# A change to a kernel

A Trainium2 kernel in Tile. Each change is traced through the code before it is run; then its result is given, and at the end why.

## The inputs

From the reference program:

~~~python
D_MODEL = 1024
BATCH = 1
SEQ = 256
DEPTH = 2
CTX_LEN = 256
GRID_W = 64
N_EVEN = (DEPTH + 1) // 2
N_ODD = DEPTH // 2
N_MOD = 9
D_FF = 2816
EPS = 1e-6
DA_HEADS = 4
DA_HD = 64
DA_VD = 2 * DA_HD
ML_HEADS = 4
ML_QK = 64
ML_V = 128
ML_CONV = 3
GLA_HEADS = 4
GLA_K = 128
GLA_V = 256
GLA_RANK = 16
GLA_TAU = 16.0
CHUNK = 64
Q_BLOCK = 128
ROPE_BASE = 10000.0
ROPE_AXIS = DA_HD // 2
EVEN_SPLITS = (DA_HEADS * 2 * DA_HD, DA_HEADS * 2 * DA_HD, DA_HEADS * DA_VD,
               2 * ML_HEADS * ML_QK, ML_HEADS * ML_V, ML_HEADS * ML_V, 4 * ML_HEADS)
EVEN_IN = sum(EVEN_SPLITS)
ODD_SPLITS = (GLA_HEADS * GLA_K, GLA_HEADS * GLA_K, GLA_HEADS * GLA_V, GLA_HEADS * GLA_V, 2 * GLA_RANK)
ODD_IN = sum(ODD_SPLITS)
_first_inputs = first_inputs
_narrow_inputs = first_inputs
N_MIXERS = 3
ROPE_THETA = 10000.0
LN_EPS = 1e-5
RMS_EPS = 1e-6
D_FF_2 = 4 * D_MODEL
MLA_HEADS = 8
MLA_Q_RANK = 512
MLA_KV_RANK = 256
MLA_NOPE = 128
MLA_ROPE = 64
MLA_V = 128
NA_HEADS = 16
def setup_inputs(seed=0):
    out = dict(first_inputs(seed))
    for name, value in second_inputs(seed + 1).items():
        if name != "x":
            out[name + "_2"] = value
    return out
def setup_inputs(seed=0):
    import zlib
    import numpy as np
    out = dict(_drawn_inputs(seed))
    spreads = {}
    factors = {'mlstm_conv_b': 3.464,
     'mlstm_norm_g': 3.177,
     'mla_q_norm_2': 8.0,
     'mla_kv_norm_2': 8.0,
     'na_b_qkv_2': 8.0,
     'na_rpb_2': 8.0}
    for name, (base, spread) in spreads.items():
        noise = np.random.default_rng([zlib.crc32(name.encode()), seed]).standard_normal(out[name].shape)
        drawn = base * np.exp(spread * noise) if base else spread * noise
        out[name] = jnp.asarray(drawn.astype(out[name].dtype))
    for name, factor in factors.items():
        out[name] = (out[name] * factor).astype(out[name].dtype)
    return out
~~~

## The kernel

This version passes the check below. Parts that the changes do not touch are left out, as marked.

~~~python
import math
from contextlib import ExitStack
import numpy as np
import concourse.bacc as bacc
import concourse.bass as bass
import concourse.tile as tile
from concourse import mybir
from concourse.bass_utils import run_bass_kernel_spmd
F32 = mybir.dt.float32
F32R = mybir.dt.float32r
I32 = mybir.dt.int32
BF16 = mybir.dt.bfloat16
AF = mybir.ActivationFunctionType
ALU = mybir.AluOpType
AX = mybir.AxisListType
D = 1024
KT = 8
T = 512
FF = 2816
HT = 22
EPS = 1e-6
LN_EPS = 1e-5
LAM_INIT = 0.8 - 0.6 * math.exp(-0.3 * 0)
ALPHA = (2.0 * 2) ** 0.25
CH = 1024
ORDERED = (mybir.EngineType.PE, mybir.EngineType.DVE, mybir.EngineType.Activation)
RAW_BUFS = 5
HL_BUFS = 4
SLOT = 2064
# ... lines 30 to 37 stand in the diff
SEGS = (slice(0, 256), slice(256, 512))
VEC = {}
def _layout_vecs():
    n = 0
    for name, w in (("norm_g", 48), ("ada_b", 144), ("ada_b_2", 96), ("final_g", 8), ("ln1_g", 16), ("ln1_b", 16),
                    ("ln2_g", 16), ("ln2_b", 16), ("diff_g", 1), ("ml_g", 4), ("gla_g", 2), ("conv_w", 12),
                    ("conv_b", 4), ("gate_b", 1), ("q_norm", 4), ("kv_norm", 2), ("b_qk", 16), ("c", 16)):
        VEC[name] = slice(n, n + w)
        n += w
    return n
NVEC = _layout_vecs()
W_KINDS = ("w", "w0", "w1", "wa")
RAW_ONLY = ("ada1", "ada2", "na_bias")
class Unit:
    def __init__(self, keys, start, post):
        self.keys, self.start, self.post = keys, start, post
def build(nc, tc, ctx, A, stop=None):
    const = ctx.enter_context(tc.tile_pool(name="const", bufs=1))
    wraw = ctx.enter_context(tc.tile_pool(name="wraw", bufs=RAW_BUFS))
    whl = ctx.enter_context(tc.tile_pool(name="whl", bufs=HL_BUFS))
    slots = ctx.enter_context(tc.tile_pool(name="slots", bufs=N_SLOTS))
    tmp = ctx.enter_context(tc.tile_pool(name="tmp", bufs=TMP_BUFS))
    tiny = ctx.enter_context(tc.tile_pool(name="tiny", bufs=96))
    tiny32 = ctx.enter_context(tc.tile_pool(name="tiny32", bufs=6))
    psum = ctx.enter_context(tc.tile_pool(name="psum", bufs=8, space=bass.MemoryType.PSUM))
    V, ACT, PE, G = nc.vector, nc.scalar, nc.tensor, nc.gpsimd
    FULL, CTX, X = slice(0, 512), slice(0, 256), slice(256, 512)
    def slot(dt=F32):
        return slots.tile([128, SLOT], dt, tag="slot", name="slot")
    def tt():
        return tmp.tile([128, TMP], F32, tag="t", name="t")
    def small(w):
        if w > 4:
            return tiny32.tile([128, 32], F32, tag="tiny32", name="tiny32")[:, 0:w]
        return tiny.tile([128, 4], F32, tag="tiny", name="tiny")[:, 0:w]
    def bank():
        return psum.tile([128, 512], F32, tag="p", name="p")
    def f32(ap):
        return ap.bitcast(F32)
    vec = const.tile([128, NVEC], F32, name="vec")
    cst = const.tile([128, 640], F32, name="cst")
    xT = const.tile([128, KT, T], F32, name="xT")
    ones = const.tile([128, 128], F32, name="ones")
    mean4 = const.tile([128, 128], F32, name="mean4")
    sB = const.tile([128, 2, 1024], F32, name="sB")
    ident = cst[:, 0:128]
    cosT = cst[:, 128:384]
    sinT = cst[:, 384:640]
    def v(name, i=0, w=None):
        s = VEC[name]
        return vec[:, s.start + i: s.start + i + (w or 1)]
    V.memset(ones, 1.0)
    V.memset(mean4, 1.0 / 512)
    NM = (72, 72, 48, 48)
    mods = [const.tile([128, n, 2], F32, name=f"mod{i}") for i, n in enumerate(NM)]
    def silu_s():
        ACT.activation(out=sB, in_=sB, func=AF.Silu)
    def load_s(b):
        nc.sync.dma_start(out=sB, in_=A["c_rep"][b])
        if b:
            silu_s()
    items = []
    def do(fn, *args):
        items.append(("do", fn, args))
    def in_order(fn):
        n = len(items)
        fn()
        new = items[n:]
        del items[n:]
        start = []
        do(lambda: start.append(len(nc.cur_bb.bb.instructions)))
        items.extend(new)
        def chain():
            last = {}
            for i in nc.cur_bb.bb.instructions[start[0]:]:
                if i.engine in ORDERED:
                    if i.engine in last:
                        tc.add_manual_dep(i, last[i.engine].name, mybir.DependencyInfo(
                            mybir.DependencyClass.NoSync, mybir.DependencyReason.DATA), reason="order")
                    last[i.engine] = i
# ... lines 118 to 131 left out
    def run_items():
# ... lines 133 to 145 left out
        def split_hi():
            key = ws[st["split"]]
            raw, n, _ = chunks[key]
# ... lines 149 to 214 left out
    class HL:
        def __init__(self, n, given=None):
# ... lines 217 to 222 left out
            else:
                self.s, self.o = [[slot(F32R) for _ in range((n + 3) // 4)] for _ in range(2)], (0, 0)
# ... lines 225 to 239 left out
    def run_units(units, seg, hooks=None):
# ... lines 241 to 249 left out
        for k in range(kt):
            for u, outs in work:
                for _, f in outs:
# ... lines 253 to 256 left out
        for u, outs in work:
            u.post(seg, *[ps for ps, _ in outs])
# ... lines 259 to 268 left out
    def pieces(units, seg):
        n = seg.stop - seg.start
        work = []
        def piece(k):
# ... lines 273 to 276 left out
            for _, _, f in work:
                f(k)
            if k == units[0].kt - 1:
                for u, ps, _ in work:
# ... lines 281 to 295 left out
    def ada(n):
        for _ in range(n):
# ... lines 298 to 316 left out
            acc = Acc()
            for k in range(8):
                acc.add(xT[:, k, :], FULL, square=True)
            sel = self.sel = small(2)
            V.tensor_tensor(sel, ident[:, 0:2], ident[:, 32:34], ALU.add)
            for j in range(2, 4):
                V.tensor_tensor(sel, sel, ident[:, 32 * j:32 * j + 2], ALU.add)
            self.r = rms_stats(acc, FULL, D, EPS)
            self.last[1] = V.memset(self.s0[:, 0, 4:5], 0.0).ins
        def spread(self):
            bc = rms_spread(self.r, FULL)
            for s in range(2):
                self.norm.bc[s] = bc[:, SEGS[s]]
        def ada(self, q):
            ps = bank()
            for h in range(2):
                raw = self.raws[q, h]
                for j in range(4):
                    PE.matmul(ps[32 * j:32 * j + 32, :], self.s0[:, 4 * h + j, :], raw[:, j * 512:(j + 1) * 512], start=h == 0,
                              stop=h == 1, tile_position=(0, 32 * j))
            sb = self.sb = tt()
            i = ACT.activation(out=sb[:, 0:512], in_=ps, func=AF.Copy)
            self.last[0] = i.ins
        def ada2(self, q):
            sb = self.sb
            if q == 0:
                R["h"] = HL(8)
                self.spread()
            tp = bank()
            for i in range(4):
                PE.matmul(tp[:, 2 * i:2 * i + 2], sb[:, i * 128:(i + 1) * 128], self.sel, start=True, stop=True)
            for i, m in enumerate(self.norm.m):
                b = v("ada_b", m * 8 + 2 * q, 2).unsqueeze(2).broadcast_to([128, 2, 2])
                V.tensor_tensor(mod(0, m)[:, 2 * q:2 * q + 2, :], tp[:, 4 * i:4 * i + 4].rearrange("p (k r) -> p k r", r=2), b, ALU.add)
            a = mod(0, self.norm.m[1])[:, 2 * q:2 * q + 2, :]
            V.scalar_tensor_tensor(a, a, 1.0, self.norm.g[:, 2 * q:2 * q + 2].unsqueeze(2).broadcast_to([128, 2, 2]), ALU.add, ALU.mult)
            for s in range(2):
                self.last = list(self.norm.apply(s, (2 * q, 2 * q + 1)))
        def split(self, fn):
            with tc.issue_after(self.last[0]), tc.issue_after(self.last[1]):
                fn()
        def matmuls(self, q):
            u = self.units[q // 2]
            ps = bank()
            self.work.append([ps, u.start[q % 2](FULL, ps), 0])
            for w in self.work:
                for k in range(w[2], 2 * q + 2):
                    w[1](k)
                w[2] = 2 * q + 2
        def end(self):
            for i, u in enumerate(self.units):
                u.post(FULL, *[w[0] for w in self.work[2 * i:2 * i + 2]])
        def program(self):
            do(self.begin)
            for q in range(4):
                do(self.ada, q)
                items.append(("w0", self.units[q // 2].keys[q % 2]))
                do(self.ada2, q)
                do(self.matmuls, q)
            do(self.end)
            for u in self.units:
                free(u)
            do(self.split, silu_s)
    def mod(li, m):
        return mods[li][:, m * 8:m * 8 + 8, :]
    def bias_mod(li, m):
        b = v("ada_b" if li < 2 else "ada_b_2", (li % 2) * NM[li] + m * 8, 8).unsqueeze(2).broadcast_to([128, 8, 2])
        V.tensor_tensor(mod(li, m), mod(li, m), b, ALU.add)
    def shift_mod(li, m):
        bias_mod(li, m)
    def scale_mod(li, m, g):
        bias_mod(li, m)
        a = mod(li, m)
        if g is None:
            V.tensor_scalar(a, a, 1.0, None, ALU.add)
        else:
            V.scalar_tensor_tensor(a, a, 1.0, g.unsqueeze(2).broadcast_to([128, 8, 2]), ALU.add, ALU.mult)
    def gate_mod(li, m, f):
        bias_mod(li, m)
        if f != 1.0:
# ... lines 397 to 407 stand in the diff
            self.n = {0: 0, 256: 0}
        def add(self, src, seg, square=False):
            a = self.t[:, seg]
            first = self.n[seg.start] == 0
            for q in range(seg.start, seg.stop, 256):
                self.n[q] += 1
            if first:
                if square:
                    ACT.activation(out=a, in_=src, func=AF.Square)
                else:
                    ACT.activation(out=a, in_=src, func=AF.Copy)
            elif square:
                sq = tt()
                ACT.activation(out=sq[:, seg], in_=src, func=AF.Square)
                V.tensor_tensor(a, a, sq[:, seg], ALU.add)
            else:
                V.tensor_tensor(a, a, src, ALU.add)
    def tok_sums(ps, o, acc, seg):
        w = (seg.stop - seg.start) // 128
        for j in range(w):
            PE.matmul(ps[:, o + j:o + j + 1], acc.t[:, seg.start + j * 128:seg.start + (j + 1) * 128], ones[:, 0:1], start=True,
                      stop=True)
    def spread(bc, o, r, w):
        dg = tt()
        for j in range(w):
            i = V.tensor_scalar(dg[:, j * 128:(j + 1) * 128], ident, r[:, j:j + 1], None, ALU.mult)
        PE.matmul(bc[:, o:o + w * 128], ones, dg[:, 0:w * 128], start=True, stop=True)
        R["after"] = i.ins
    def rms_stats(acc, seg, n, eps):
        w = (seg.stop - seg.start) // 128
        ps = bank()
        tok_sums(ps, 0, acc, seg)
        r, va = small(w), small(w)
        V.tensor_scalar(va, ps[:, 0:w], 1.0 / n, eps, ALU.mult, ALU.add)
        rsqrt_newton(r, va, w)
        return r
    def rms_spread(r, seg):
        bc = bank()
        spread(bc, 0, r, (seg.stop - seg.start) // 128)
        return bc
    def split_act(src, hi, lo, eng=None):
        ACT.activation(out=hi, in_=src, func=AF.Copy)
        (eng or V).tensor_tensor(lo, src, f32(hi), ALU.subtract)
    class AdaNorm:
        def __init__(self, li, shift, scale, g):
            self.li, self.m, self.g = li, (shift, scale), g
            self.r, self.bc = {}, {}
        def begin(self):
            shift_mod(self.li, self.m[0])
            scale_mod(self.li, self.m[1], self.g)
            R["h"] = HL(8)
        def stats(self, s):
            self.r[s] = rms_stats(R["acc"], SEGS[s], D, EPS)
        def spread(self, s):
            self.bc[s] = rms_spread(self.r[s], SEGS[s])
        def apply(self, s, ks):
            seg, h = SEGS[s], R["h"]
            for k in ks:
                a, b = mod(self.li, self.m[1])[:, k, s:s + 1], mod(self.li, self.m[0])[:, k, s:s + 1]
                t = tt()[:, 0:256]
                V.scalar_tensor_tensor(t, xT[:, k, seg], a, self.bc[s][:, 0:256], ALU.mult, ALU.mult)
                i = ACT.activation(out=h.at(0, k, seg), in_=t, func=AF.Identity, bias=b)
                j = V.scalar_tensor_tensor(h.at(1, k, seg), t, b, f32(h.at(0, k, seg)), ALU.add, ALU.subtract)
            return i.ins, j.ins
    class FinalNorm:
        def __init__(self, li):
            self.li = li
        def begin(self):
            shift_mod(self.li, 0)
            scale_mod(self.li, 1, None)
            R["h"] = HL(8)
            modulate(R["h"], self.li, 0, 1, 0, range(8))
        def stats(self, s):
            self.r = rms_stats(R["acc"], SEGS[s], D, EPS)
        def spread(self, s):
            self.bc = rms_spread(self.r, SEGS[s])
        def apply(self, s, ks):
            for k in ks:
                x = xT[:, k, SEGS[s]]
                V.scalar_tensor_tensor(x, x, v("final_g", k), self.bc[:, 0:256], ALU.mult, ALU.mult)
                modulate(R["h"], self.li, 0, 1, s, [k])
    def modulate(h, li, shift, scale, s, ks):
        seg = SEGS[s]
        for k in ks:
# ... lines 492 to 496 left out
            (V if k % 2 else G).tensor_tensor(h.at(1, k, seg), t, f32(h.at(0, k, seg)), ALU.subtract)
    class LayerNorm:
# ... lines 499 to 514 left out
        def stats(self, s):
# ... lines 516 to 519 left out
            sm, va, t = small(2), small(2), small(2)
            V.tensor_scalar(sm, ps[:, 0:2], -1.0 / D, None, ALU.mult)
            V.tensor_scalar(va, ps[:, 2:4], 1.0 / D, LN_EPS, ALU.mult, ALU.add)
            V.tensor_tensor(t, sm, sm, ALU.mult)
            V.tensor_tensor(va, va, t, ALU.subtract)
            r = small(2)
            rsqrt_newton(r, va, 2)
# ... lines 527 to 533 left out
        def apply(self, s, ks):
            seg, bc = SEGS[s], self.bc[s]
            for k in ks:
# ... lines 537 to 541 left out
                if self.li is not None:
# ... lines 543 to 546 left out
                    (V if k % 2 else G).tensor_tensor(h.at(1, k, seg), t, f32(h.at(0, k, seg)), ALU.subtract)
# ... lines 548 to 586 left out
    def run_entries(units, hooks):
# ... lines 588 to 602 left out
        def context():
            for u in units:
                outs[u] = [bank() for _ in u.start]
# ... lines 606 to 613 left out
    def boundary(exits, norm, entries, e_segs, n_segs):
# ... lines 615 to 626 left out
        if two:
# ... lines 628 to 631 left out
            hooks[0] = {EX[0]: [soon(norm.stats, 0)]}
            hooks[EX[1]] = {EX[2]: [soon(norm.spread, 0), apply(0, range(0, 8 if entries else 3))]}
            for i, u in enumerate(exits):
                do(run_units, [u], X, hooks[i])
                free(u)
                if i >= EX[1]:
                    items.extend(("wa", k) for k in keys[1 if i == EX[1] else i + 1:i + 2])
# ... lines 639 to 650 left out
        if tuple(n_segs) == (0, 1):
            run_entries(entries, {EN[0]: [soon(norm.stats, 1)], EN[1]: [soon(norm.spread, 1), apply(1, range(8))]})
# ... lines 653 to 713 left out
    def rope(ps, dst, seg):
# ... lines 715 to 717 left out
        if seg.stop == 512:
            p = ps[:, 256 - o:512 - o]
            t = tt()
            sh, t1 = t[:, 0:256], t[:, 256:512]
            V.stream_shuffle(sh, p, [(i + 16) % 32 for i in range(32)])
            V.tensor_tensor(t1, p, cosT, ALU.mult)
            G.tensor_tensor(sh, sh, sinT, ALU.mult)
            V.tensor_tensor(dst[:, X], t1, sh, ALU.add)
# ... lines 726 to 749 left out
    def pieces_B(keys, act, post):
        outs = []
        def piece(i):
            p, c = divmod(i, 8)
            if c == 0:
                outs[:] = [bank()[:, 0:256] for _ in range(2)]
# ... lines 756 to 770 left out
    class Even:
# ... lines 772 to 794 left out
        def conv_post(self, t, seg, ps):
# ... lines 796 to 800 left out
            G.memset(pad[:, :, 0:1], 0.0)
            G.memset(pad[:, :, 257:258], 0.0)
# ... lines 803 to 809 left out
        def gates(self):
            E = self.E
            gz = E["gz"]
            ab, lf, rm, beta, dr, mt = [tt()[:, 0:512] for _ in range(6)]
# ... lines 814 to 818 left out
            G.memset(rm[0:64], 1.0)
            G.memset(rm[0:32].rearrange("p (b t) -> p b t", b=4)[:, :, 0:1], 0.0)
            G.memset(rm[32:64].rearrange("p (b t) -> p b t", b=4)[:, :, 127:128], 0.0)
            G.memset(dr[0:64], 0.0)
# ... lines 823 to 875 left out
        def v_post(self, name, c):
            E = self.E
            def post(t, ps):
                if name not in E:
                    E[name] = slot()
                    if name == "mv":
                        G.memset(E[name][:, 0:2064].rearrange("p (t h e) -> p t h e", t=4, h=4)[:, :, :, 128:129], 1.0)
# ... lines 883 to 944 left out
        def ml_weights(self, hd, d):
# ... lines 946 to 953 left out
            if True:
                t2 = tt()
                place = [sc[:, d * 1024:d * 1024 + 512], sc[:, d * 1024 + 512:d * 1024 + 1024], t2[:, 0:256], t2[:, 256:512]]
                pd = {}
                for o, b in enumerate(self.BO[d]):
                    blocks = sorted(self.BO[d][o:])
                    at = {tb_: place[o][:, i * 128:i * 128 + 128] for i, tb_ in enumerate(blocks)}
                    for e in range(4 - o):
# ... lines 962 to 965 left out
                        if e == 0:
# ... lines 967 to 969 left out
                            G.affine_select(dm, dm, pattern=[[sg, 128]], compare_op=ALU.is_ge, fill=0.0, base=0,
# ... lines 971 to 1063 left out
        def merge_stats(self, which, hd):
            E = self.E
            va, rs = small(4), small(4)
            V.tensor_scalar(va, E[which][:, 4 * hd:4 * hd + 4], 1.0 / 128, EPS, ALU.mult, ALU.add)
            rsqrt_newton(rs, va, 4)
# ... lines 1069 to 1110 left out
        def middle(self):
# ... lines 1112 to 1141 left out
            def more(n):
                for _ in range(n):
# ... lines 1144 to 1180 left out
    class Odd:
# ... lines 1182 to 1194 left out
        def lr_post(self, seg, ps):
# ... lines 1196 to 1205 left out
            G.memset(O["lr"][32:33, seg], 1.0)
# ... lines 1207 to 1308 left out
        def scores(self, u):
# ... lines 1310 to 1322 left out
            G.affine_select(a2, a2, pattern=[[0, 2], [sg, 128]], compare_op=ALU.is_ge, fill=0.0, base=0, channel_multiplier=-sg)
            O["at", u] = at
        def outs(self, u):
# ... lines 1326 to 1340 left out
            for c in range(2):
                mc = [m for m in mm if m[0] == c]
                for i, (_, l, r) in enumerate(mc):
# ... lines 1344 to 1352 left out
        def merge_stats(self, hd):
            O = self.O
            va, rs = small(2), small(2)
            V.tensor_scalar(va, O["os"][:, 2 * hd:2 * hd + 2], 1.0 / 256, EPS, ALU.mult, ALU.add)
            rsqrt_newton(rs, va, 2)
# ... lines 1358 to 1448 left out
    def pipeline(units, stages, before=lambda step: None):
# ... lines 1450 to 1906 left out
~~~

## The check

Each version is built for the chip and then run in the instruction-level simulator with its race detector on. The run must end, and the outputs must be finite and agree with the reference within bounds. A version can fail by a data race, a semaphore race, a deadlock, NaN or inf, wrong values, a read of memory that it has not written, or a refusal by the build. The simulator fills memory that was never written with NaN and refuses most reads of bytes that still belong to an earlier tile. Tile gives a tile its slot at its first write; tiles of one tag take their slots in the order in which the code first writes them, while other ready work may be reordered; a deadlock over slots is found when the kernel is built.

## Change 1, to the kernel above

~~~diff
--- before.py
+++ after.py
@@ -30,8 +30,8 @@
 N_SLOTS = 12
 TMP = 516
 AHEAD = 300
-EX = (6,2,2)
-EN = (2,6)
+EX = (6, 2, 1)
+EN = (2, 7)
 TMP_BUFS = 9
 GROUPS = (6, 8, 8)
 NEG = -1e30
@@ -397,11 +397,10 @@
             V.tensor_scalar(mod(li, m), mod(li, m), f, None, ALU.mult)
     def rsqrt_newton(out, va, w):
         t1, t2 = small(w), small(w)
-        V.tensor_scalar(out.bitcast(I32), va.bitcast(I32), -0.5, 1597463007.0, ALU.mult, ALU.add)
-        for _ in range(3):
-            V.tensor_tensor(t1, out, out, ALU.mult)
-            V.scalar_tensor_tensor(t2, t1, -0.5, va, ALU.mult, ALU.mult)
-            V.scalar_tensor_tensor(out, t2, 1.5, out, ALU.add, ALU.mult)
+        G.tensor_scalar(out, va, -0.5, None, ALU.pow)
+        V.tensor_tensor(t1, out, out, ALU.mult)
+        V.scalar_tensor_tensor(t2, t1, -0.5, va, ALU.mult, ALU.mult)
+        V.scalar_tensor_tensor(out, t2, 1.5, out, ALU.add, ALU.mult)
     class Acc:
         def __init__(self):
             self.t = tt()
~~~

### Trace

1. The hunks, in order.
   - Hunk 1: `EX` goes from `(6,2,2)` to `(6, 2, 1)`, and `EN` from `(2,6)` to `(2, 7)`. These index the hook dictionaries in `boundary`. No tile, tag or shape is named.
   - Hunk 2: in `rsqrt_newton` the integer seed `V.tensor_scalar(out.bitcast(I32), ...)` becomes `G.tensor_scalar(out, va, -0.5, None, ALU.pow)`. The three Newton rounds become one. The tiles are `out`, `va`, `t1` and `t2`, all from `small(w)`.

2. Hunk 1, `EX[2]`. The printed hook entries are `hooks[0] = {EX[0]: [soon(norm.stats, 0)]}` and `hooks[EX[1]] = {EX[2]: [soon(norm.spread, 0), apply(0, ...)]}`. `EX[0]` and `EX[1]` are unchanged, so stats stays on exit unit 0 at key 6, and spread and apply stay on unit 2, at key 1 instead of 2. Can spread now come before `self.r[s]` exists? `for i, u in enumerate(exits)` emits unit 0, unit 1 and unit 2 in turn, so unit 0 key 6 precedes unit 2 key 1 by all of unit 1. `self.r[0]` is set in `stats` before `self.bc[0]` is built from it. Closed by that loop order.

3. Can key 1 fail to fire? `run_units` runs `for k in range(kt)`, and key 2 was reached in the passing code. If keys are compared with that `k`, any loop reaching 2 also reaches 1. The comparison itself is in left-out lines. Does one step earlier need more storage? Spread through `rms_spread` takes one `bank()` and one `tt()`; the apply takes one `tt()` per k. The same unit's output banks are live at k=1 as at k=2, so the peak in that unit is unchanged.

4. Hunk 1, `EN[1]`. `run_entries(entries, {EN[0]: [soon(norm.stats, 1)], EN[1]: [soon(norm.spread, 1), apply(1, range(8))]})` now has keys 2 and 7. Stats at 2 still precedes spread at 7, so `self.r[1]` is set before its read. Is 7 a key that is reached? The entries consume `R["h"] = HL(8)`, with eight k tiles, 0 to 7; a loop over those has 7 as its last trip. The loop body that looks keys up is in the left-out lines 588 to 602, so this cannot be checked further. If 7 is visited, the writes of `h.at(0, k, X)` and `h.at(1, k, X)` are emitted within the context pass, ahead of the X pass that needs them. In the `if two` case, the context pass reads the segment 0 half, written by `apply(0, range(0, 8 if entries else 3))` during the exits. Nothing printed shows a read of X columns between trips 6 and 7.

5. Hunk 2, legality. GpSimd may not touch PSUM, by the Trainium skill's PSUM page. Who writes `va`? In `rms_stats`, `V.tensor_scalar(va, ps[:, 0:w], ...)` reads PSUM on VectorE and writes `va = small(w)`, a tile from the SBUF pool `tiny`. In `LayerNorm.stats`, `va` and `r` are `small(2)`. In the two `merge_stats`, they are `small(4)` and `small(2)`. So at every printed call both operands of the new GpSimd instruction are SBUF fp32, `[128, 2]` or `[128, 4]`, starting at partition 0. The argument form, one scalar then `None` then one op, is that of `V.tensor_scalar(sm, ps[:, 0:2], -1.0 / D, None, ALU.mult)`. Whether `pow` is implemented on that engine the Trainium skill does not say; no printed line rules it out.

6. Ordering across engines. The chain is now V writes `va`, G reads it and writes `out`, V reads `out`. These are ordinary tile accesses, for which Tile inserts the semaphores. Are there GpSimd-to-GpSimd reads across cores? The new instruction's input comes from VectorE, and it is elementwise on the same partitions, so no neighbouring Pool result feeds it. In `LayerNorm.stats` the last write of `va` is `V.tensor_tensor(va, va, t, ALU.subtract)`, again VectorE. Could the write of `out` meet an old user of its slot? `out` is a fresh `small` tile, so the slot release is part of its first write.

7. Deadlock over slots. `small(w)` with w at most 4 uses `tiny` with 96 buffers. First writes in code order are `va`, then `out`, `t1` and `t2`, the same sequence as before; only the engine of `out` changed. In LN the order is `sm`, `va`, `t`, `out`, `t1`, `t2`, also unchanged. No tile is added.

8. Deadlock over engine order. `chain()` links only engines in `ORDERED`: PE, DVE and Activation. Pool is absent, so the new instruction gets no manual edge. Can the DVE chain close a cycle through it? Each manual edge goes from an instruction to the preceding one on its engine in program order, and the data edges V to G to V also run forward. A graph whose edges all run forward has no cycle. `issue_after(self.last[0])` and `issue_after(self.last[1])` use an ACT and a DVE instruction from `apply` or the `memset`; neither is the replaced line.

9. Values. Take va = 1: pow gives 1; t1 = 1, t2 = -0.5, and out = (−0.5+1.5)·1 = 1. Take va = 1e-6, the floor in `rms_stats`: pow gives about 1000; t1 = 1e6, t2 = -0.5, out = 1000. With a relative seed error e, one Newton step leaves about 1.5e². Even e = 1e-3 leaves 1.5e-6, whereas the former seed of a few percent needed three rounds. Can NaN arise? A negative base would give it. The mean squares plus EPS are positive; the LN variance is E[x²] − mean² + 1e-5, which is positive unless cancellation exceeds 1e-5, and the rows are normalised over 1024 features with real spread. The integer line is gone altogether, so no bit pattern is reinterpreted.

10. Weighing. No certain fault was found. The riskiest new access is the GpSimd `pow` on `va`, closed as to memory by `small` allocating from the SBUF pool `tiny`, and as to order by Tile's dependency from the VectorE write. The remaining doubts are whether the builder accepts `pow` on that engine, and the unseen lookup of key 7. The forecast is that the version passes.

Verdict before the run: it passes the check (chance of passing: 83 in 100).

### Result

The version was refused by the build.

~~~text
AssertionError: tensor_scalar on nc.gpsimd: op0=pow and op1=bypass must each be one of bypass, add, subtract, mult, max, min, is_equal, is_gt, is_ge, is_le, is_lt, the Pool engine's TENSOR_SCALAR op set (neuron-cc: NCC_IXCG966 "Instruction engine check failed (Pool)"; a bit-vector op pair is a Vector-engine-only form there, NCC_IBIR766). not_equal and the bit-vector ops run on nc.vector.tensor_scalar; divide, pow, mod and abs_max on neither engine's tensor_scalar
  line 206, in run_items: it[1](*it[2])
  line 324, in begin: self.r = rms_stats(acc, FULL, D, EPS)
  line 441, in rms_stats: rsqrt_newton(r, va, w)
  line 400, in rsqrt_newton: G.tensor_scalar(out, va, -0.5, None, ALU.pow)
~~~

## Why change 1 failed

Another version passed the same check. Against the failing version:

~~~diff
--- before.py
+++ after.py
@@ -30,8 +30,8 @@
 N_SLOTS = 12
 TMP = 516
 AHEAD = 300
-EX = (6, 2, 1)
-EN = (2, 7)
+EX = (4, 1, 7)
+EN = (3, 7)
 TMP_BUFS = 9
 GROUPS = (6, 8, 8)
 NEG = -1e30
@@ -397,10 +397,11 @@
             V.tensor_scalar(mod(li, m), mod(li, m), f, None, ALU.mult)
     def rsqrt_newton(out, va, w):
         t1, t2 = small(w), small(w)
-        G.tensor_scalar(out, va, -0.5, None, ALU.pow)
-        V.tensor_tensor(t1, out, out, ALU.mult)
-        V.scalar_tensor_tensor(t2, t1, -0.5, va, ALU.mult, ALU.mult)
-        V.scalar_tensor_tensor(out, t2, 1.5, out, ALU.add, ALU.mult)
+        V.tensor_scalar(out.bitcast(I32), va.bitcast(I32), -0.5, 1597463007.0, ALU.mult, ALU.add)
+        for _ in range(3):
+            V.tensor_tensor(t1, out, out, ALU.mult)
+            V.scalar_tensor_tensor(t2, t1, -0.5, va, ALU.mult, ALU.mult)
+            V.scalar_tensor_tensor(out, t2, 1.5, out, ALU.add, ALU.mult)
     class Acc:
         def __init__(self):
             self.t = tt()
~~~

The build refuses one instruction, `G.tensor_scalar(out, va, -0.5, None, ALU.pow)`, where `G` is `nc.gpsimd`. The rule comes from the message: on the Pool engine both `tensor_scalar` ops must be one of bypass, add, subtract, mult, max, min or the listed comparisons. Here op0 is `pow`, and the op left out counts as bypass. The message adds that divide, pow, mod and abs_max run on "neither engine's tensor_scalar", so moving the line to `nc.vector` would not have helped.

The order of events is short. `run_items` runs the queued `begin`, which calls `rms_stats(acc, FULL, D, EPS)`. That calls `rsqrt_newton(r, va, w)`, and the first line after the `small(w)` tiles is refused while the kernel is being built. Operands, memory and ordering play no part.

In the repair, the second hunk restores `V.tensor_scalar(out.bitcast(I32), va.bitcast(I32), -0.5, 1597463007.0, ALU.mult, ALU.add)` and three Newton rounds. Its ops, `mult` and `add`, run on VectorE, and no `pow` remains in that routine. This cures the fault, since the refused instruction is gone. The three rounds belong with the coarser seed. The first hunk's `EX` and `EN` values do not bear on the refusal.

On a chip. The build refuses this version, so no program exists and nothing reaches a chip.

The trace in hindsight. Step 5 went wrong. It checked memory, dtype, shape and argument form, then wrote: "Whether `pow` is implemented on that engine the Trainium skill does not say; no printed line rules it out." The open question was taken as leave, and step 10 carried it as a mere doubt. It was the deciding question, because `ALU.pow` is the one operand new in kind.

The code gave a hint before the run. Every printed `tensor_scalar` uses `mult` or `add`, and the old routine took an integer seed and three rounds to get an inverse square root, a long way round if a single `pow` were available. The printed `G` compute lines are `tensor_tensor`, `memset` and `affine_select`; none is a `tensor_scalar`. That is a hint only; the op list itself stands in the message.

Steps 6 to 9 argue order, slots and values for an instruction that cannot be built, so their pass conclusions are not run. Step 9's relative seed error of 1e-3 was assumed. Step 8's list of what `self.last` can hold leaves out the ACT copy in `ada`, kept by `self.last[0] = i.ins`; that is not the replaced line either, so its point stands.

To carry over. When a change gives an ALU op to another engine's `tensor_scalar`, check that op against the engine's op set as well as the operand memory: by this message, `pow` is refused in `tensor_scalar` on both `nc.gpsimd` and `nc.vector`.
